# A change to a kernel

A Trainium2 kernel in raw Bass. Each change is traced through the code before it is run; then its result is given, and at the end why.

## The inputs

From the reference program:

~~~python
D_MODEL = 1024
BATCH = 1
SEQ = 512
DEPTH = 2
GRID_W = 64
CTX_LEN = 256
N_MIXERS = 4
RMS_EPS = 1e-6
D_FF = 4 * D_MODEL
GA_HEAD_DIM = 128
GA_N_HEADS = D_MODEL // GA_HEAD_DIM
GA_N_KV = 2
GA_GROUP = GA_N_HEADS // GA_N_KV
ROPE_THETA = 10000.0
Q_BLOCK = 128
HY_ORDER = 2
HY_SHORT = 3
HY_FILTER_HIDDEN = 64
HY_BANDS = 16
HY_EMB = 1 + 2 * HY_BANDS
HY_DECAY_SHORT = 0.3
HY_DECAY_LONG = 1.5
HY_TARGET = 1e-2
SSM_D_INNER = 2 * D_MODEL
SSM_HEAD_DIM = 64
SSM_N_HEADS = SSM_D_INNER // SSM_HEAD_DIM
SSM_GROUPS = 4
SSM_D_STATE = 128
SSM_CONV = 3
SSM_CHUNK = 128
SSM_GN = SSM_GROUPS * SSM_D_STATE
SSM_IN_DIM = 2 * SSM_D_INNER + 2 * SSM_GN + 2 * SSM_N_HEADS
NA_HEAD_DIM = 64
NA_N_HEADS = D_MODEL // NA_HEAD_DIM
NA_KH = 8
NA_KW = 16
kernel_name = 'hybrid_dit_interleaved_prefix_ctx'
~~~

The reference program's inputs, by name, type and shape:

~~~text
x: float32 [1, 512, 1024]
c: float32 [1, 1024]
ctx: float32 [1, 256, 1024]
c_ctx: float32 [1024]
ada_w: float32 [2, 1024, 6144]
ada_b: float32 [2, 6144]
norm_g: float32 [2, 4, 1024]
mlp_w1: float32 [2, 1024, 4096]
mlp_w2: float32 [2, 4096, 1024]
ga_w_in: float32 [1, 1024, 1536]
ga_q_gain: float32 [1, 128]
ga_k_gain: float32 [1, 128]
ga_w_out: float32 [1, 1024, 1024]
hy_w_in: float32 [1, 1024, 3072]
hy_conv_w: float32 [1, 3, 3072]
hy_conv_b: float32 [1, 3072]
hy_f_w1: float32 [1, 33, 64]
hy_f_b1: float32 [1, 64]
hy_f_w2: float32 [1, 64, 64]
hy_f_b2: float32 [1, 64]
hy_f_w3: float32 [1, 64, 4096]
hy_f_freq: float32 [1, 2, 64]
hy_skip: float32 [1, 2, 1024]
hy_w_out: float32 [1, 1024, 1024]
ssm_w_in: float32 [0, 1024, 5184]
ssm_conv_w: float32 [0, 3, 3072]
ssm_conv_b: float32 [0, 3072]
ssm_dt_bias: float32 [0, 2, 32]
ssm_a_log: float32 [0, 2, 32]
ssm_d: float32 [0, 32]
ssm_norm_g: float32 [0, 2048]
ssm_w_out: float32 [0, 2048, 1024]
na_w_in: float32 [0, 1024, 3072]
na_rpb: float32 [0, 16, 15, 31]
na_w_out: float32 [0, 1024, 1024]
~~~

## The kernel

This version passes the check below. Parts that the changes do not touch are left out, as marked.

~~~python
import math
from contextlib import ExitStack
import concourse.bass as bass
import concourse.mybir as mybir
import numpy as np
F32 = mybir.dt.float32
F32R = mybir.dt.float32r
ALU = mybir.AluOpType
ACT = mybir.ActivationFunctionType
AX = mybir.AxisListType
P = 128
D = 1024
KC = D // P
NT = 512
NC = 256
NK = NT + NC
KT = NK // P
HD = 128
NH = 8
NKV = 2
GROUP = NH // NKV
QT = NT // P
EPS = 1e-6
FH = 64
NFEAT = 33
GRID_W = 64
QUARTERS = 4
QKV_ORDER = (0, 1, 2, 3, 8, 9, 4, 5, 6, 7, 10, 11)
QKV_UNITS = len(QKV_ORDER)
UNIT_Q = [QKV_ORDER.index(h) for h in range(NH)]
UNIT_K = [QKV_ORDER.index(NH + g) for g in range(NKV)]
UNIT_V = [QKV_ORDER.index(NH + NKV + g) for g in range(NKV)]
OUT_UNITS = 8
MLP_UNITS = QUARTERS * 16
HY_UNITS = 24
U_QKV = 0
U_OUT0 = U_QKV + QKV_UNITS
U_MLP0 = U_OUT0 + OUT_UNITS
U_HY = U_MLP0 + MLP_UNITS
U_OUT1 = U_HY + HY_UNITS
U_MLP1 = U_OUT1 + OUT_UNITS
UNITS = U_MLP1 + MLP_UNITS
AHEAD = 3
ADA_START = [0, 16, 48, 96]
ADA_RING = 4
ADA_QUARTER = 48 // QUARTERS
C_G, C_AB, C_QG, C_KG = 0, 64, 160, 161
C_CW, C_CB, C_SK, C_F = 162, 234, 258, 274
NCOLS = 280
CE, CO, SE, SO, CEI, SEI = range(6)
TWO_PI_A = 6.28125
TWO_PI_B = float(np.float32(2 * math.pi - 6.28125))
TWO_PI_C = float(np.float32(2 * math.pi - 6.28125 - TWO_PI_B))
MAGIC = 12582912.0
def build(nc, xT, ctxT, cT, cols, wpack, apack, fw1, fw2, fw3, featsT, decay, tables, consts, ropes, fdram, out):
    with ExitStack() as ctx:
        def sb(name, shape, dt=F32, stack=ctx):
            return stack.enter_context(nc.sbuf_tensor(name, shape, dt))
        def sem(name):
            return ctx.enter_context(nc.semaphore(name))
# ... lines 61 to 73 left out
        S = sb("scratch", [P, 12, NT])
# ... lines 75 to 90 left out
        with ExitStack() as area:
            thi = sb("thi", [P, 6, NT], F32R, area)
            tlo = sb("tlo", [P, 6, NT], F32R, area)
            fs = sb("fs", [P, 12, NT], F32, area)
        with ExitStack() as area:
            khi = sb("khi", [P, NKV, NK], F32R, area)
# ... lines 97 to 119 left out
        AB = ctx.enter_context(nc.psum_tensor("bank01", [P, 2, NT], F32))
        B2 = ctx.enter_context(nc.psum_tensor("bank2", [P, NT], F32))
        B3 = ctx.enter_context(nc.psum_tensor("bank3", [P, NT], F32))
        SC = ctx.enter_context(nc.psum_tensor("bank45", [P, 2, NT], F32))
        SD = ctx.enter_context(nc.psum_tensor("bank67", [P, 2, NT], F32))
        SCD = (SC, SD)
        small_in = sem("small_in")
        x_in = sem("x_in")
        table_in = sem("table_in")
        w3_in = sem("w3_in")
        decay_in = [sem(f"decay_in{n}") for n in range(2)]
        ctx_in = sem("ctx_in")
        rope_in = sem("rope_in")
        table2_in = sem("table2_in")
        filt_in = sem("filt_in")
        filt_out = sem("filt_out")
        raw_in = [sem(f"raw_in{n}") for n in range(2)]
        arow_in = [sem(f"arow_in{n}") for n in range(ADA_RING)]
        ysq_done = sem("ysq_done")
        yss_done = sem("yss_done")
        x_out = sem("x_out")
        hi_done = sem("hi_done")
        lo_done = sem("lo_done")
        unit_done = sem("unit_done")
        evac_done = sem("evac_done")
        eps_set = sem("eps_set")
        silu_e = sem("silu_e")
        silu_done = sem("silu_done")
# ... lines 148 to 160 left out
        tlo_done = sem("tlo_done")
        gen_done = sem("gen_done")
        gen_used = sem("gen_used")
        w3_done = sem("w3_done")
# ... lines 165 to 168 left out
        fodd_done = sem("fodd_done")
        fout_done = sem("fout_done")
        xsq_done = sem("xsq_done")
        xss_done = sem("xss_done")
# ... lines 173 to 227 left out
        conv_done = sem("conv_done")
        z3_hi = sem("z3_hi")
        z3_lo = sem("z3_lo")
        own_act = sem("own_act")
        own_dve = sem("own_dve")
        own_pool = sem("own_pool")
        block = ctx.enter_context(nc.Block())
        FPAIR = ((hhi, hlo), (ghi, glo))
        FE = (fs[:, 8, :], fs[:, 9, :])
        FO = (fs[:, 10, :], S[:, 4, :])
        DEC = (fs[:, 11, :], S[:, 9, :])
        POOL_FROM = 4
        def halves_read(m):
            return 2 * POOL_FROM + 4 * (m - POOL_FROM + 1)
        GEN = (AB[:, 0, :], AB[:, 1, :], B2[:, :], B3[:, :])
        JOBS, turn = [], 0
        for u in range(QKV_UNITS):
            if u in UNIT_Q:
                h = UNIT_Q.index(u)
                JOBS.append((u, AB[:, u % 2, :], NT, turn, False, ghi[:, h, :], glo[:, h, :]))
            elif u in UNIT_K:
                g = UNIT_K.index(u)
                JOBS.append((u, SCD[g][:, 0, :], NT, turn, True, khi[:, g, 0:NT], klo[:, g, 0:NT]))
                JOBS.append((u, SCD[g][:, 1, 0:NC], NC, None, True, khi[:, g, NT:NK], klo[:, g, NT:NK]))
            turn += 1
        ROPE = [n for n, job in enumerate(JOBS) if job[3] is not None]
        SCORE = [b[:, :, :].rearrange("p a b -> p (a b)")[:, 0:NK] for b in SCD]
        CSQ = fs[:, 0:4, :].rearrange("p a (b n) -> p (a b) n", b=2)
        CRS = tap2[:, 0, 0:NC]
        CTX_STEPS = {1: range(3), 2: range(3, 6), 3: range(6, KC)}
        XH = [S[:, 4 + j % 4, :] for j in range(KC)]
        YC = [y[:, j, :] for j in range(KC)]
        PROB = [S[:, 2 * n:2 * n + 2, :].rearrange("p a b -> p (a b)")[:, 0:NK] for n in range(2)]
        FP, FP_, FQ, FQ_ = (araw[:, n // 2, n % 2 * NT:(n % 2 + 1) * NT] for n in range(4))
        UNIT_RAW = (es[:, 0, :], tap2[:, 0, :])
        UNIT_TAPS = (es[:, 1, :], tap2[:, 1, :])
        SPEC = (S[:, 10, :], es[:, 2, :], S[:, 11, :], S[:, 8, :])
        XC, XC_, XS, XS_ = (S[:, 8 + n, :] for n in range(4))
        def jobs_of(t):
            return [(n, job) for n, job in enumerate(JOBS) if job[0] == t]
        def split_first(t):
            return any(len(jobs_of(s)) > 1 for s in (t, t - 1, t - 2))
        NQ = NH * QT
        STAGES = [(0, 0), (0, 1), (1, 0), (1, 1)]
        BOUND = [(0, 1, 0, 2, 0, 24), (0, 3, 1, 0, 1, 0), (1, 1, 1, 2, 1, 24), (1, 3, None, None, None, None)]
        NORMS_BEFORE = 2
        FCOL = {n: C_F + n for n in range(4)}
        def f(ap):
            return ap.bitcast(F32)
        crow = S[:, 6:8, :].rearrange("p a b -> p (a b)")
        def arow_slot(a, k):
            if a < ADA_START[1]:
                return afirst[:, k, :]
            if k < 2:
                return araw[:, k, :]
            if a < 48:
                return S[:, 4 + 2 * k:6 + 2 * k, :].rearrange("p a b -> p (a b)")
            return amore[:, k - 2, :]
        def gcol(l, n, j):
            return gain[:, l, n, j:j + 1]
        def shift(l, t, j, v=0):
            return mods[:, 96 * v + 48 * l + t + j:96 * v + 48 * l + t + j + 1]
        class Own:
            def __init__(self, eng, s):
                self.eng, self.s, self.n = eng, s, 0
            def __call__(self, ins):
                self.wait(self.mark(ins))
            def mark(self, ins):
                self.n += 1
                ins.then_inc(self.s, 1)
                return self.n
            def wait(self, n):
                self.eng.wait_ge(self.s, n)
        def complex_product(own, op, t, c, s, fp, fq):
            m = own.mark(op(t, c, fp, ALU.mult))
            own.wait(m)
            m = own.mark(op(c, c, fq, ALU.mult))
            n = own.mark(op(fp, s, fp, ALU.mult))
            own.wait(m)
            m = own.mark(op(fq, s, fq, ALU.mult))
            own.wait(n)
            last = op(c, c, fp, ALU.add)
            return m, last
        @block.sync
        def _(sp):
# ... lines 313 to 317 left out
            sp.dma_start(S[0:FH, 10, FH:2 * FH], fw2).then_inc(small_in, 16)
            sp.dma_start(fs[0:FH, 0:8, :], fw3).then_inc(w3_in, 16)
            sp.dma_start(S[:, 0:6, :], tables).then_inc(table_in, 16)
            def load_decay(n):
                q, tt = divmod(n, 4)
                if n >= 2:
                    sp.wait_ge(gen_used, 2 * n - 2)
                sp.dma_start(DEC[n % 2], decay[q // 2, tt]).then_inc(decay_in[n % 2], 16)
            def load_ada(a):
                if ADA_RING <= a < 16:
                    sp.wait_ge(adal_done, a - ADA_RING + 1)
                sp.dma_start(arow_slot(a, a % ADA_RING), apack[a]).then_inc(arow_in[a % ADA_RING], 16)
            def load_unit(u, s):
                sp.wait_ge(hi_done, u - 1)
                sp.wait_ge(lo_done, u - 1)
                sp.dma_start(raw[:, s, :], wpack[u]).then_inc(raw_in[s], 16)
# ... lines 334 to 339 left out
            for q in range(5):
                for ft in range(2):
                    for n in (4 * q + 2 * ft + 2, 4 * q + 2 * ft + 3):
                        if n < 16:
                            load_decay(n)
                        if n + 2 < 16:
                            load_ada(n + 2)
                    if q == 0:
                        sp.dma_start(raw[:, ft, :], wpack[ft]).then_inc(raw_in[ft], 16)
                    else:
                        m = 2 * (q - 1) + ft
                        if m == 5:
                            sp.wait_ge(eo_lo, 32)
                            sp.dma_start(ctxs[:, :, :], ctxT).then_inc(ctx_in, 16)
                        if m == 7:
                            load_unit(2, 0)
                            load_unit(3, 1)
                        sp.wait_ge(fout_done, 4 * m + 4)
                        sp.dma_start(fdram[m], S[:, 0:4, :]).then_inc(filt_out, 16)
            def load_units(u0, u1):
                if u0 % 2:
                    load_unit(u0, 1)
                    u0 += 1
                with sp.Fori(0, (u1 - u0) // 2) as i:
                    for s in range(2):
                        load_unit(u0 + 2 * i + s, s)
                if u1 % 2:
                    load_unit(u1 - 1, 0)
            load_units(4, U_OUT0 + 5)
            sp.wait_ge(job_sin, len(ROPE))
            sp.wait_ge(job_cos, len(ROPE))
# ... lines 371 to 380 left out
            def load_quarter(q, last=False):
                for s in range(16):
                    load_unit(U_MLP0 + 5 + 16 * q + s, (s + 1) % 2)
                    if s < ADA_QUARTER - (ADA_RING if last else 0):
                        sp.wait_ge(asum1_done, ADA_QUARTER * q + s + 1)
                        sp.dma_start(arow_slot(48, s % ADA_RING),
                                     apack[48 + ADA_RING + ADA_QUARTER * q + s]).then_inc(arow_in[s % ADA_RING], 16)
            with sp.Fori(0, QUARTERS - 1) as q:
                load_quarter(q)
            load_quarter(QUARTERS - 1, last=True)
            load_units(U_HY + 5, UNITS)
            for j in range(KC):
                sp.wait_ge(x_done, 3 * KC + j + 1)
                sp.dma_start(out[j], x[:, j, :]).then_inc(x_out, 16)
            sp.wait_ge(filt_out, 8 * 16)
            sp.wait_ge(x_out, KC * 16)
        @block.gpsimd
        def _(pool):
            nc.gpsimd.memset(epst[:, :], EPS).then_inc(eps_set, 1)
            pool.dma_start(araw[:, :, 0:NT], ropes).then_inc(rope_in, 16)
            def x_squares(j):
                dst = S[:, 6 + (j == 0), :]
                ins = nc.gpsimd.tensor_tensor(dst, x[:, j, :], x[:, j, :], ALU.mult)
                if j:
                    own(ins)
                    ins = nc.gpsimd.tensor_tensor(S[:, 7, :], S[:, 7, :], S[:, 6, :], ALU.add)
                ins.then_inc(xsq_done, 1)
                pool.wait_ge(xsq_done, j + 1)
            own = Own(pool, own_pool)
            pool.wait_ge(crow_done, 4)
            for a in range(16):
                pool.wait_ge(arow_in[a % ADA_RING], 16 * (a // ADA_RING + 1))
                if a >= 2:
                    pool.wait_ge(asum_done, a - 1)
                nc.gpsimd.tensor_tensor(cdiag[:, a % 2, :], arow_slot(a, a % ADA_RING), crows[:, 1, :],
                                        ALU.mult).then_inc(amul_done, 1)
                if a == 4:
                    pool.wait_ge(x_in, 16)
                    pool.wait_ge(fmlp_done, 2)
                if 5 <= a < 5 + KC:
                    x_squares(a - 5)
            for m in range(POOL_FROM, 8):
                pool.wait_ge(fodd_done, halves_read(m))
                pool.wait_ge(filt_out, 16 * m)
                for n, (a, b, op) in enumerate(((tap2[:, 0, :], S[:, 10, :], ALU.add),
                                                (tap2[:, 0, :], S[:, 10, :], ALU.subtract),
                                                (tap2[:, 1, :], S[:, 11, :], ALU.add),
                                                (S[:, 11, :], tap2[:, 1, :], ALU.subtract))):
                    nc.gpsimd.tensor_tensor(S[:, n, :], a, b, op).then_inc(fout_done, 1)
            pool.wait_ge(rope_in, 16)
            PT = nc.gpsimd.tensor_tensor
            def lo_part(u):
                pool.wait_ge(hi_done, u + 1)
                PT(wlo[:, u % 4, :], raw[:, u % 2, :], f(whi[:, u % 4, :]), ALU.subtract).then_inc(lo_done, 1)
            pool.wait_ge(lo_done, AHEAD)
            for t in range(QKV_UNITS):
                lo_part(t + AHEAD)
                for n, job in jobs_of(t - 1):
                    if job[3] is not None:
                        r = job[3]
                        pool.wait_ge(job_qn, n + 1)
# ... lines 442 to 445 left out
            for a in range(16, 48):
                pool.wait_ge(arow_in[a % ADA_RING], 16 * (a // ADA_RING + 1))
                slot = arow_slot(a, a % ADA_RING)
                nc.gpsimd.tensor_tensor(slot, slot, crow, ALU.mult).then_inc(amul_done, 1)
            def y_squares(b):
                for j in range(KC):
                    if b == 0 and j in (0, 2, 4):
                        third = j // 2
                        if third:
                            pool.wait_ge(tlo_done, third + 1)
                        else:
                            pool.wait_ge(asum_done, 48)
                        pool.dma_start(S[:, 8:10, :], tables[:, 2 * third:2 * third + 2, :]).then_inc(table2_in, 16)
                    if b % 2 == 0:
                        pool.wait_ge(evac_done, (U_OUT0, U_OUT1)[b // 2] + j + 1)
                    else:
                        pool.wait_ge(y_done, b // 2 * 32 + 24 + j + 1)
                    dst = S[:, 10 + (j == 0), :]
                    ins = nc.gpsimd.tensor_tensor(dst, y[:, j, :], y[:, j, :], ALU.mult)
                    if 0 < j < KC - 1:
                        own(ins)
                        ins = nc.gpsimd.tensor_tensor(S[:, 11, :], S[:, 11, :], S[:, 10, :], ALU.add)
                    ins.then_inc(ysq_done, 1)
                    pool.wait_ge(ysq_done, b * KC + j + 1)
            def x_pairs(b):
                for i in range(KC // 2):
                    pool.wait_ge(sq_done, b * KC + 2 * i + 2)
                    nc.gpsimd.tensor_tensor(y[:, 2 * i, :], y[:, 2 * i, :], y[:, 2 * i + 1, :],
                                            ALU.add).then_inc(pair_done, 1)
            y_squares(0)
            x_pairs(0)
            pool.wait_ge(h_done, 3 * KC)
            nc.gpsimd.memset(y, 0.0).then_inc(y_zero, 1)
            pool.wait_ge(g_done, 32)
            y_squares(1)
            x_pairs(1)
            pool.wait_ge(asum1_done, 48)
            def load_spectrum(m):
                o, c = STAGES[m // 2]
                if m:
                    pool.wait_ge(filt_used, m)
                else:
                    pool.wait_ge(filt_out, 8 * 16)
                pool.dma_start(araw[:, :, :].rearrange("p a (b n) -> p (a b) n", b=2),
                               fdram[2 * (2 * c + o) + m % 2]).then_inc(filt_in, 16)
            def hy_prep(n):
                lo_part(U_HY + n + AHEAD)
            def mirrored(m):
                pool.wait_ge(filt_in, 16 * (m + 1))
                pool.wait_ge(spec_free, m + 1)
                e3 = es[:, 3, :]
                n, last = complex_product(own, PT, e3, XC_, XS_, FP_, FQ_)
                last.then_inc(mirror_done, 1)
                own.wait(n)
                PT(e3, e3, FQ_, ALU.subtract).then_inc(mirror_done, 1)
                pool.wait_ge(mirror_done, 2 * m + 2)
# ... lines 502 to 517 left out
            pool.wait_ge(h_done, 5 * KC)
            nc.gpsimd.memset(y, 0.0).then_inc(y_zero, 1)
            pool.wait_ge(g_done, 64)
            y_squares(3)
        @block.scalar
        def _(act):
            own = Own(act, own_act)
            A = nc.scalar.activation
            def prep(u, s, r):
                act.wait_ge(raw_in[r], (u - r) * 8 + 16)
                if not isinstance(u, int) or u >= 4:
                    act.wait_ge(unit_done, u - 3)
                A(whi[:, s, :], raw[:, r, :], ACT.Copy).then_inc(hi_done, 1)
            def operand_hi(k, hi, l, t, v, buf, js):
                for j in js:
                    act.wait_ge(ht_done, k * KC + j + 1)
                    A(hi[:, j, :], buf[j], ACT.Identity, bias=shift(l, t, j, v)).then_inc(hhi_done, 1)
# ... lines 535 to 545 left out
            def filter_his(n):
                q, tt = divmod(n, 4)
                hi = FPAIR[q % 2][0]
                if q >= 2:
                    act.wait_ge(fdft_done, 2 * (q - 1))
                if tt == 0:
                    act.wait_ge(row0_done, q + 1)
                else:
                    act.wait_ge(gen_used, 2 * n + 1)
                A(hi[:, tt, :], FE[n % 2], ACT.Copy).then_inc(eo_hi, 1)
                act.wait_ge(gen_used, 2 * n + 2)
                A(hi[:, 4 + tt, :], FO[n % 2], ACT.Copy).then_inc(eo_hi, 1)
                act.wait_ge(amul_done, n + 1)
                A(cdiag[:, n % 2, :], cdiag[:, n % 2, :], ACT.Copy,
                  accum_out=mods[:, 96 + n:97 + n]).then_inc(asum_done, 1)
            def filter_odds(m):
                act.wait_ge(fdft_done, m + 1)
                if m:
                    act.wait_ge(fout_done, 4 * m)
                A(S[:, 10, :], SC[:, 1, :], ACT.Copy).then_inc(fodd_done, 1)
                A(S[:, 11, :], SD[:, 1, :], ACT.Copy).then_inc(fodd_done, 1)
                if m >= POOL_FROM:
                    A(tap2[:, 0, :], SC[:, 0, :], ACT.Copy).then_inc(fodd_done, 1)
                    A(tap2[:, 1, :], SD[:, 0, :], ACT.Copy).then_inc(fodd_done, 1)
            for q in range(4):
                for ft in range(2):
                    filter_his(4 * q + 2 * ft)
                    filter_his(4 * q + 2 * ft + 1)
                    if q:
                        filter_odds(2 * (q - 1) + ft)
            act.wait_ge(eps_set, 1)
            act.wait_ge(xss_done, 1)
            A(S[:, 9, :], B2[:, :], ACT.Sqrt, scale=1.0 / D, bias=epst[:, 0:1]).then_inc(sd_done, 1)
            act.wait_ge(fdft_done, 6)
            operand_hi(0, hhi, 0, 0, 0, XH, range(2))
            filter_odds(6)
            operand_hi(0, hhi, 0, 0, 0, XH, range(2, KC))
            prep(0, 0, 0)
            prep(1, 1, 1)
            act.wait_ge(ctx_in, 16)
            act.wait_ge(gen_done, 32)
            A(CSQ, ctxs[:, :, :], ACT.Square).then_inc(csq_done, 1)
            filter_odds(7)
            def value_his(t):
                for n, (_, ps, w, r, key, hi, lo) in jobs_of(t):
                    act.wait_ge(job_full, n + 1)
                    A(hi, S[:, 10 + r % 2, :] if r is not None else S[:, 8 + n % 2, 0:w], ACT.Copy).then_inc(job_hi, 1)
            prep(2, 2, 0)
            for t in range(QKV_UNITS + 2):
# ... lines 595 to 606 left out
                if split_first(t):
                    value_his(t - 2)
                if t < QKV_UNITS:
                    act.wait_ge(unit_done, t + 1)
                if t in UNIT_V:
                    g = UNIT_V.index(t)
                    A(vt[:, g, :], SCORE[g], ACT.Copy).then_inc(evac_done, 1)
                for i, (n, (_, ps, w, r, key, hi, lo)) in enumerate(jobs_of(t)):
                    if n >= 2:
                        act.wait_ge(job_ss, n - 1)
                    A(S[:, 4 + n % 2, 0:w], ps, ACT.Square).then_inc(job_sq, 1)
                    if n == 0:
                        act.wait_ge(filt_out, 8 * 16)
                    if n >= 4:
                        act.wait_ge(job_lo, n - 3)
                    ins = A(S[:, n % 4, 0:w], ps, ACT.Copy)
                    if i + 1 < len(jobs_of(t)):
                        own(ins)
                    else:
                        ins.then_inc(evac_done, 1)
                if not split_first(t):
                    value_his(t - 2)
                if t - 1 in UNIT_V:
                    g = UNIT_V.index(t - 1)
                    act.wait_ge(vt_done, g + 1)
                    A(vhi[:, :, g, :].rearrange("p (a b) c -> p a b c", a=2),
                      AB[:, :, 0:3 * P].rearrange("p a (b c) -> p a b c", b=3), ACT.Copy).then_inc(vhi_done, 1)
            for n in range(NQ + 5):
                if n >= 6 and n % 2 == 0:
                    m = (n - 6) // 2
                    act.wait_ge(pv_done, m + 1)
# ... lines 638 to 664 left out
            def out_units(u0):
                for j in range(OUT_UNITS):
                    u = u0 + j
                    prep(u + AHEAD, (j + AHEAD) % 4, (j + AHEAD) % 2)
                    act.wait_ge(unit_done, u + 1)
                    A(y[:, j, :], AB[:, j % 2, :], ACT.Copy).then_inc(evac_done, 1)
                    if u0 == U_OUT0 and j in (1, 3, 5):
                        third = j // 2
                        act.wait_ge(table2_in, 16 * (third + 1))
                        A(t2hi[:, 2 * third:2 * third + 2, :], S[:, 8:10, :], ACT.Copy).then_inc(thi_done, 1)
# ... lines 675 to 687 left out
            def quarter(l, q, last=False):
                u0 = (U_MLP0, U_MLP1)[l] + 16 * q
                c0 = l * 32 + 8 * q
                for j in range(8):
                    prep(u0 + j + AHEAD, (j + AHEAD) % 4, (j + AHEAD) % 2)
                    act.wait_ge(unit_done, u0 + j + 1)
                    if j < 2:
                        if not isinstance(c0, int) or c0:
                            act.wait_ge(y_done, c0)
                            act.wait_ge(g_done, c0)
                    else:
                        act.wait_ge(g_done, c0 + j - 1)
                    A(S[:, 8 + j % 2, :], AB[:, j % 2, :], ACT.Relu).then_inc(evac_done, 1)
# ... lines 701 to 718 left out
            def hy_unit(n):
                u = U_HY + n
                act.wait_ge(unit_done, u + 1)
                if n >= 2:
                    act.wait_ge(tap_done, n - 1)
                A(UNIT_RAW[n % 2], AB[:, n % 2, :], ACT.Copy).then_inc(evac_done, 1)
                act.wait_ge(evac_done, u + 1)
                centre = y[:, n, :] if n < KC else UNIT_TAPS[n % 2]
                A(centre, UNIT_RAW[n % 2], ACT.Identity, scale=col[:, C_CW + 24 + n:C_CW + 25 + n],
                  bias=col[:, C_CB + n:C_CB + n + 1]).then_inc(centre_done, 1)
            def hy_prep(n):
                u = U_HY + n + AHEAD
                prep(u, u % 4, u % 2)
# ... lines 732 to 734 left out
            def z_hi(k):
                for tt in range(4):
                    act.wait_ge(zt_done, 4 * k + tt + 1)
                    A(zhi[:, tt, :], SCD[tt // 2][:, tt % 2, :], ACT.Copy).then_inc(zhi_done, 1)
            def skip(k):
                o, c = STAGES[k]
                for j in range(4 * c, 4 * c + 4):
                    A(y[:, j, :], y[:, j, :], ACT.Copy,
                      scale=col[:, C_SK + 8 * o + j:C_SK + 8 * o + j + 1]).then_inc(skip_done, 1)
            def odd_halves(m):
                act.wait_ge(dft_done, m + 1)
                if m:
                    act.wait_ge(spec_lo, 4 * m)
                A(S[:, 9, :], SC[:, 1, :], ACT.Copy).then_inc(odd_done, 1)
                A(S[:, 10, :], SD[:, 1, :], ACT.Copy).then_inc(odd_done, 1)
            def spectrum_hi(m):
                if m % 2 == 0 and m:
                    act.wait_ge(inv_done, 2 * m)
                for i, e in enumerate((0, 2, 1, 3)):
                    act.wait_ge(spec_full, 4 * m + i + 1)
                    A(ghi[:, 2 * e + m % 2, :], SPEC[e], ACT.Copy).then_inc(spec_hi, 1)
# ... lines 756 to 782 left out
            def z3_his(j):
                A(ghi[:, j, :], y[:, j, :], ACT.Copy).then_inc(z3_hi, 1)
# ... lines 785 to 800 left out
        def _(dve):
            own = Own(dve, own_dve)
            TT = nc.vector.tensor_tensor
            STT = nc.vector.scalar_tensor_tensor
            TS = nc.vector.tensor_scalar
            def prep(u, s, r):
                dve.wait_ge(hi_done, u + 1)
                TT(wlo[:, s, :], raw[:, r, :], f(whi[:, s, :]), ALU.subtract).then_inc(lo_done, 1)
            def inverse_root(nb, dst, w):
                dve.wait_ge(sd_done, nb + 1)
                nc.vector.reciprocal(dst[:, 0:w], dst[:, 0:w]).then_inc(rs_done, 1)
                dve.wait_ge(rs_done, nb + 1)
            def operand(k, src, buf, rs, gains, hi, lo, l, t, v, js):
                w = hi.shape[2]
                def lo_part(j):
                    dve.wait_ge(hhi_done, k * KC + j + 1)
                    STT(lo[:, j, :], buf[j], shift(l, t, j, v), f(hi[:, j, :]), ALU.add,
                        ALU.subtract).then_inc(h_done, 1)
                for j in js:
                    if k == 0 and j >= 4:
                        dve.wait_ge(h_done, j - 3)
                    STT(buf[j], src[:, j, :], gains[:, j:j + 1], rs[:, 0:w], ALU.mult,
                        ALU.mult).then_inc(ht_done, 1)
                    if j > js[0]:
                        lo_part(j - 1)
                lo_part(js[-1])
# ... lines 827 to 838 left out
                def scaled(dst, m, g, v=0):
                    return STT(dst, mods[:, 96 * v + 48 * l + 8 * m:96 * v + 48 * l + 8 * m + 8], 1.0, col[:, C_G + 8 * g:C_G + 8 * g + 8], ALU.add, ALU.mult)
                def gated(dst, m, g):
                    return TT(dst, mods[:, 48 * l + 8 * m:48 * l + 8 * m + 8], col[:, C_G + 8 * g:C_G + 8 * g + 8], ALU.mult)
# ... lines 843 to 863 left out
            dve.wait_ge(w3_in, 16)
            w3 = fs[0:FH, 0:8, :].rearrange("p (o d c) n -> p o d c n", o=2, d=2)
            for o in range(2):
                TT(w3[:, o, 0], w3[:, o, 0], w3[:, o, 1], ALU.add).then_inc(w3_done, 1)
# ... lines 868 to 885 left out
            def filter_tile(n):
                tt = n % 4
                dve.wait_ge(decay_in[n % 2], 16 * (n // 2 + 1))
                for d, dst in enumerate((FE[n % 2], FO[n % 2])):
                    dve.wait_ge(gen_done, 2 * n + d + 1)
                    if n >= 2:
                        dve.wait_ge(eo_lo, 2 * n - 3 + d)
# ... lines 893 to 899 left out
            def modulate_latent(a):
                dve.wait_ge(amul_done, a + 1)
                dve.wait_ge(arow_in[a % ADA_RING], 16 * (a // ADA_RING + 1))
                slot = arow_slot(a, a % ADA_RING)
                nc.vector.tensor_tensor_reduce(slot, slot, crows[:, 0, :], 1.0, 0.0, ALU.mult, ALU.add,
                                               mods[:, a:a + 1]).then_inc(adal_done, 1)
            def filter_los(n):
                q, tt = divmod(n, 4)
                hi, lo = FPAIR[q % 2]
                dve.wait_ge(eo_hi, 2 * n + 1)
                TT(lo[:, tt, :], FE[n % 2], f(hi[:, tt, :]), ALU.subtract).then_inc(eo_lo, 1)
                dve.wait_ge(eo_hi, 2 * n + 2)
                TT(lo[:, 4 + tt, :], FO[n % 2], f(hi[:, 4 + tt, :]), ALU.subtract).then_inc(eo_lo, 1)
            def filter_outs(m):
                dve.wait_ge(fodd_done, 2 * m + 2)
                if m:
                    dve.wait_ge(filt_out, 16 * m)
                TT(S[:, 0, :], SC[:, 0, :], S[:, 10, :], ALU.add).then_inc(fout_done, 1)
                TT(S[:, 1, :], SC[:, 0, :], S[:, 10, :], ALU.subtract).then_inc(fout_done, 1)
                TT(S[:, 2, :], SD[:, 0, :], S[:, 11, :], ALU.add).then_inc(fout_done, 1)
                TT(S[:, 3, :], S[:, 11, :], SD[:, 0, :], ALU.subtract).then_inc(fout_done, 1)
            for q in range(4):
                for ft in range(2):
                    n = 4 * q + 2 * ft
                    filter_tile(n)
                    filter_tile(n + 1)
                    filter_los(n)
                    modulate_latent(n)
                    filter_los(n + 1)
                    modulate_latent(n + 1)
                    if q and 2 * (q - 1) + ft < POOL_FROM:
                        filter_outs(2 * (q - 1) + ft)
            modulation(0)
            inverse_root(0, S[:, 9, :], NT)
            operand(0, x, XH, S[:, 9, :], gain[:, 0, 0, :], hhi, hlo, 0, 0, 0, range(KC))
            prep(0, 0, 0)
            prep(1, 1, 1)
            def value_lo(n, full, hi, lo):
                dve.wait_ge(job_hi, n + 1)
                TT(lo, full, f(hi), ALU.subtract).then_inc(job_lo, 1)
            prep(2, 2, 0)
            for t in range(QKV_UNITS + 2):
                if t == 1:
                    inverse_root(1, CRS, NC)
                if t in CTX_STEPS:
                    operand(1, ctxs, [ctxs[:, j, :] for j in range(KC)], CRS, gainc, chi, clo, 0, 0, 1, CTX_STEPS[t])
                for n, (_, ps, w, r, key, hi, lo) in jobs_of(t - 2):
                    if r is not None:
                        dve.wait_ge(rope_in, 16)
                        dve.wait_ge(job_rot, r + 1)
                        dve.wait_ge(job_qn, n + 1)
                        TT(S[:, n % 4, :], B3[:, :], araw[:, 1, 0:NT], ALU.mult).then_inc(job_sin, 1)
                        dve.wait_ge(job_sin, r + 1)
                        dve.wait_ge(job_cos, r + 1)
                        full = S[:, 10 + r % 2, :]
                        TT(full, full, S[:, n % 4, :], ALU.add).then_inc(job_full, 1)
                    else:
                        full = S[:, 8 + n % 2, 0:w]
                        dve.wait_ge(job_qn, n + 1)
# ... lines 959 to 961 left out
                for n, (_, ps, w, r, key, hi, lo) in jobs_of(t - 1):
# ... lines 963 to 965 left out
                    if n >= 2:
                        dve.wait_ge(job_lo, n - 1)
                    g = col[:, C_KG:C_KG + 1] if key else qg[:, 0:1]
                    STT(S[:, 8 + n % 2, 0:w], S[:, n % 4, 0:w], g, S[:, 6 + n % 2, 0:w], ALU.mult,
                        ALU.mult).then_inc(job_qn, 1)
# ... lines 971 to 983 left out
            def o_lo(m):
                dve.wait_ge(ohi_done, m + 1)
                cols_ = slice((m % 2) * 2 * P, (m % 2 + 1) * 2 * P)
                TT(hlo[:, m // 2, cols_], (B2, B3)[m % 2][:, 0:2 * P], f(hhi[:, m // 2, cols_]), ALU.subtract).then_inc(olo_done, 1)
            for n in range(NQ + 5):
# ... lines 989 to 1003 left out
                if n < NQ:
# ... lines 1005 to 1007 left out
                    nc.vector.tensor_reduce(out=nmax[:, n % 2:n % 2 + 1], in_=SCORE[n % 2], op=ALU.max,
                                            axis=AX.X, negate=True).then_inc(nmax_done, 1)
                if n >= 6 and n % 2 == 0:
                    o_lo((n - 6) // 2)
            modulation(1)
# ... lines 1013 to 1028 left out
            def quarter(l, q, last=False):
                u0 = (U_MLP0, U_MLP1)[l] + 16 * q
                c0 = l * 32 + 8 * q
                def modulate(s):
                    if l == 0 and s < ADA_QUARTER:
                        dve.wait_ge(arow_in[s % ADA_RING], 16 * (13 + 3 * q + s // ADA_RING))
                        slot = arow_slot(48, s % ADA_RING)
                        nc.vector.tensor_tensor_reduce(slot, slot, crow1[:, :], 1.0, 0.0, ALU.mult, ALU.add,
                                                       asum[:, s:s + 1]).then_inc(asum1_done, 1)
# ... lines 1038 to 1074 left out
            def hy_unit(n):
                dve.wait_ge(centre_done, n + 1)
                raw_unit = UNIT_RAW[n % 2]
                dst = y[:, n, :] if n < KC else UNIT_TAPS[n % 2]
                own(STT(dst[:, 1:NT], raw_unit[:, 0:NT - 1], col[:, C_CW + n:C_CW + n + 1], dst[:, 1:NT],
                        ALU.mult, ALU.add))
                ins = STT(dst[:, 0:NT - 1], raw_unit[:, 1:NT], col[:, C_CW + 48 + n:C_CW + 49 + n], dst[:, 0:NT - 1],
                          ALU.mult, ALU.add)
                if n >= KC:
                    own(ins)
                    ins = TT(y[:, n % KC, :], y[:, n % KC, :], dst, ALU.mult)
                ins.then_inc(tap_done, 1)
            def spectrum_sums(m):
                dve.wait_ge(odd_done, 2 * m + 2)
                if m:
                    dve.wait_ge(spec_lo, 4 * m)
                c = own.mark(TT(XC, SC[:, 0, :], XC_, ALU.add))
                s = own.mark(TT(XS_, XS, SD[:, 0, :], ALU.subtract))
                own.wait(c)
                c = own.mark(TT(XC_, SC[:, 0, :], XC_, ALU.subtract))
                own.wait(s)
                s = TT(XS, SD[:, 0, :], XS, ALU.add)
                own.wait(c)
                s.then_inc(spec_free, 1)
            def spectrum_products(m):
                dve.wait_ge(filt_in, 16 * (m + 1))
                dve.wait_ge(spec_free, m + 1)
                e2 = es[:, 2, :]
                n, last = complex_product(own, TT, e2, XC, XS, FP, FQ)
                k = own.mark(last)
                own.wait(n)
                TT(e2, e2, FQ, ALU.subtract).then_inc(filt_used, 1)
                own.wait(k)
                dve.wait_ge(filt_used, m + 1)
# ... lines 1109 to 1123 left out
            def z_los(k):
                for tt in range(4):
                    dve.wait_ge(zhi_done, 4 * k + tt + 1)
                    TT(zlo[:, tt, :], SCD[tt // 2][:, tt % 2, :], f(zhi[:, tt, :]), ALU.subtract).then_inc(zlo_done, 1)
            def conv(k, i):
                j = 4 * STAGES[k][1] + i
                dve.wait_ge(inv_done, 4 * k + i + 1)
                dve.wait_ge(skip_done, 4 * k + i + 1)
                v = y[:, j, :].rearrange("p (m two) -> p two m", two=2)
                STT(v, (B2, B3)[i % 2][:, :].rearrange("p (two m) -> p two m", two=2), 1.0 / 512, v,
                    ALU.mult, ALU.add).then_inc(conv_done, 1)
            def z3_los(j):
                dve.wait_ge(z3_hi, 2 * (j % 4) + j // 4 + 1)
                TT(glo[:, j, :], y[:, j, :], f(ghi[:, j, :]), ALU.subtract).then_inc(z3_lo, 1)
# ... lines 1138 to 1180 left out
        def _(pe):
            mm = nc.tensor.matmul
            def mm3(o, lh, ll, rh, rl, first, last):
                mm(o, lh, rh, start=first, stop=False)
                mm(o, lh, rl, start=False, stop=False)
                return mm(o, ll, rh, start=False, stop=last)
            def unit_ready(u):
                pe.wait_ge(hi_done, u + 1)
                pe.wait_ge(lo_done, u + 1)
                if not isinstance(u, int) or u >= 2:
                    pe.wait_ge(evac_done, u - 1)
            def unit(u, s, o, hi, lo, chunk_ready=None):
                unit_ready(u)
                for k in range(KC):
                    if chunk_ready:
                        chunk_ready(k)
                    w = slice(k * P, (k + 1) * P)
                    ins = mm3(o, whi[:, s, w], wlo[:, s, w], hi[:, k, :], lo[:, k, :], k == 0, k == KC - 1)
                return ins
# ... lines 1200 to 1212 left out
            def filter_tile(n):
                q, tt = divmod(n, 4)
                for d in range(2):
                    i = 2 * n + d
                    if i >= 4:
                        pe.wait_ge(gen_used, i - 3)
                    mm(GEN[i % 4], S[0:FH, 8, tt * P:(tt + 1) * P], fs[0:FH, (2 * (q % 2) + d) * 2 + q // 2, :],
                       start=True, stop=True).then_inc(gen_done, 1)
            def filter_dft(m):
                q, ft = divmod(m, 2)
# ... lines 1223 to 1227 left out
                elif m:
                    pe.wait_ge(fout_done, 4 * m)
                else:
                    pe.wait_ge(crow_done, 4)
# ... lines 1232 to 1249 left out
            for t in range(QKV_UNITS + 2):
                if t in UNIT_Q:
                    unit(t, t % 4, AB[:, t % 2, :], hhi, hlo,
                         (lambda k: pe.wait_ge(h_done, k + 1)) if t == 0 else None).then_inc(unit_done, 1)
                    if t == 0:
                        pe.wait_ge(csq_done, 1)
# ... lines 1256 to 1258 left out
                elif t < QKV_UNITS:
# ... lines 1260 to 1264 left out
                    unit(t, t % 4, ps[:, 1, 0:NC], chi, clo,
                         (lambda k: pe.wait_ge(h_done, KC + k + 1)) if first else None).then_inc(unit_done, 1)
                if t - 1 in UNIT_V:
                    g = UNIT_V.index(t - 1)
# ... lines 1269 to 1288 left out
            def prob_values(m):
                pe.wait_ge(plo_done, 4 * m + 4)
                if m >= 2:
                    pe.wait_ge(olo_done, m - 1)
                g = m // 2 // GROUP
                for kt in range(KT):
                    ins = mm3((B2, B3)[m % 2][:, 0:2 * P], vhi[:, kt, g, :], vlo[:, kt, g, :],
                              phi[:, m % 2, kt, :], plo[:, m % 2, kt, :], kt == 0, kt == KT - 1)
                ins.then_inc(pv_done, 1)
# ... lines 1298 to 1340 left out
            def out_units(u0, hi, lo, ready):
                with pe.Fori(0, OUT_UNITS // 4) as i:
                    for s in range(4):
                        unit(u0 + 4 * i + s, s, AB[:, s % 2, :], hi, lo,
                             ready if s == 0 else None).then_inc(unit_done, 1)
            def quarter(l, q):
                u0 = (U_MLP0, U_MLP1)[l] + 16 * q
                c0 = l * 32 + 8 * q
                for j in range(8):
                    unit(u0 + j, j % 4, AB[:, j % 2, :], hhi, hlo,
                         (lambda k: pe.wait_ge(h_done, (2 + 2 * l) * KC + k + 1)) if j == 0 else None
                         ).then_inc(unit_done, 1)
                for j in range(8):
                    unit(u0 + 8 + j, j % 4, AB[:, j % 2, :], ghi, glo,
                         (lambda k: pe.wait_ge(g_done, c0 + k + 1)) if j == 0 else None).then_inc(unit_done, 1)
            pe.wait_ge(plo_done, 2 * NQ)
            out_units(U_OUT0, hhi, hlo, lambda k: pe.wait_ge(olo_done, NQ // 2))
# ... lines 1358 to 1361 left out
            def hy_unit(n):
                u = U_HY + n
                unit(u, u % 4, AB[:, n % 2, :], hhi, hlo,
                     (lambda k: pe.wait_ge(h_done, 3 * KC + k + 1)) if n == 0 else None).then_inc(unit_done, 1)
            for n in range(4):
                hy_unit(n)
            def transposes(k):
                if k:
                    pe.wait_ge(spec_free, 2 * k)
                for i in range(4):
                    pe.wait_ge(tap_done, 4 * k + i + 1)
                    for tt in range(4):
                        at = tt // 2 + 256 * (tt % 2)
                        ins = nc.tensor.transpose(SCD[tt // 2][:, tt % 2, i * P:(i + 1) * P],
                                                  y[:, 4 * STAGES[k][1] + i, at:at + 255:2], ident)
                        if i == 3:
                            ins.then_inc(zt_done, 1)
            def forward(k, ft):
                if ft == 0:
                    pe.wait_ge(zlo_done, 4 * k + 4)
# ... lines 1382 to 1432 left out
def even_first(n):
    return np.concatenate([np.arange(0, n, 2), np.arange(1, n, 2)])
# ... lines 1435 to 1465 left out
def units_of(w):
    n = w.shape[1] // P
    return w.reshape(KC, P, n, P).transpose(2, 1, 0, 3).reshape(n, P, D)
def kernel(**inputs):
# ... lines 1470 to 1473 left out
    def mlp_units(l):
        w1, w2 = a["mlp_w1"][l], a["mlp_w2"][l]
        parts = []
        for q in range(QUARTERS):
            parts += [units_of(w1[:, q * D:(q + 1) * D]), units_of(w2[q * D:(q + 1) * D])]
        return parts
# ... lines 1480 to 1483 left out
    def chunks(v):
        return v.reshape(-1, P).T
# ... lines 1486 to 1507 left out
    args = [nc.dram_tensor(f"in_{k}", v.shape, F32, kind="ExternalInput").ap() for k, v in arrays.items()]
    args.append(nc.dram_tensor("spectra", [8, P, 4, NT], F32, kind="Internal").ap())
    args.append(nc.dram_tensor("outT", [KC, P, NT], F32, kind="ExternalOutput").ap())
# ... lines 1511 to 1515 left out
~~~

## The check

Each version is built for the chip and then run in the instruction-level simulator with its race detector on. The run must end, and the outputs must be finite and agree with the reference within bounds. A version can fail by a data race, a semaphore race, a deadlock, NaN or inf, wrong values, a read of memory that it has not written, or a refusal by the build. The simulator fills memory that was never written with NaN and refuses most reads of bytes that still belong to an earlier tile.

## Change 1, to the kernel above

~~~diff
--- before.py
+++ after.py
@@ -237,6 +237,7 @@
         FO = (fs[:, 10, :], S[:, 4, :])
         DEC = (fs[:, 11, :], S[:, 9, :])
         POOL_FROM = 4
+        FOUT = [fs[:, 4:8, :] if m in (5, 7) else S[:, 0:4, :] for m in range(8)]
         def halves_read(m):
             return 2 * POOL_FROM + 4 * (m - POOL_FROM + 1)
         GEN = (AB[:, 0, :], AB[:, 1, :], B2[:, :], B3[:, :])
@@ -355,7 +356,7 @@
                             load_unit(2, 0)
                             load_unit(3, 1)
                         sp.wait_ge(fout_done, 4 * m + 4)
-                        sp.dma_start(fdram[m], S[:, 0:4, :]).then_inc(filt_out, 16)
+                        sp.dma_start(fdram[m], FOUT[m]).then_inc(filt_out, 16)
             def load_units(u0, u1):
                 if u0 % 2:
                     load_unit(u0, 1)
@@ -421,12 +422,14 @@
                     x_squares(a - 5)
             for m in range(POOL_FROM, 8):
                 pool.wait_ge(fodd_done, halves_read(m))
-                pool.wait_ge(filt_out, 16 * m)
+                pool.wait_ge(filt_out, 16 * (m if m <= 4 else m - 1))
+                if m == 5:
+                    pool.wait_ge(gen_done, 32)
                 for n, (a, b, op) in enumerate(((tap2[:, 0, :], S[:, 10, :], ALU.add),
                                                 (tap2[:, 0, :], S[:, 10, :], ALU.subtract),
                                                 (tap2[:, 1, :], S[:, 11, :], ALU.add),
                                                 (S[:, 11, :], tap2[:, 1, :], ALU.subtract))):
-                    nc.gpsimd.tensor_tensor(S[:, n, :], a, b, op).then_inc(fout_done, 1)
+                    nc.gpsimd.tensor_tensor(FOUT[m][:, n, :], a, b, op).then_inc(fout_done, 1)
             pool.wait_ge(rope_in, 16)
             PT = nc.gpsimd.tensor_tensor
             def lo_part(u):
@@ -571,11 +574,12 @@
                 for ft in range(2):
                     filter_his(4 * q + 2 * ft)
                     filter_his(4 * q + 2 * ft + 1)
-                    if q:
+                    if q and (q, ft) != (3, 1):
                         filter_odds(2 * (q - 1) + ft)
             act.wait_ge(eps_set, 1)
             act.wait_ge(xss_done, 1)
             A(S[:, 9, :], B2[:, :], ACT.Sqrt, scale=1.0 / D, bias=epst[:, 0:1]).then_inc(sd_done, 1)
+            filter_odds(5)
             act.wait_ge(fdft_done, 6)
             operand_hi(0, hhi, 0, 0, 0, XH, range(2))
             filter_odds(6)
@@ -616,7 +620,7 @@
                         act.wait_ge(job_ss, n - 1)
                     A(S[:, 4 + n % 2, 0:w], ps, ACT.Square).then_inc(job_sq, 1)
                     if n == 0:
-                        act.wait_ge(filt_out, 8 * 16)
+                        act.wait_ge(filt_out, 7 * 16)
                     if n >= 4:
                         act.wait_ge(job_lo, n - 3)
                     ins = A(S[:, n % 4, 0:w], ps, ACT.Copy)
@@ -941,6 +945,7 @@
             for t in range(QKV_UNITS + 2):
                 if t == 1:
                     inverse_root(1, CRS, NC)
+                    dve.wait_ge(filt_out, 8 * 16)
                 if t in CTX_STEPS:
                     operand(1, ctxs, [ctxs[:, j, :] for j in range(KC)], CRS, gainc, chi, clo, 0, 0, 1, CTX_STEPS[t])
                 for n, (_, ps, w, r, key, hi, lo) in jobs_of(t - 2):
~~~

### Trace

1. The hunks, in order.
- `FOUT`: for m = 5 and 7 the output buffer becomes `fs[:, 4:8, :]`; otherwise it stays `S[:, 0:4, :]`.
- SP: the store to `fdram[m]` reads `FOUT[m]`. It still adds 16 to `filt_out`.
- Pool: the waits for m = 4, 5, 6, 7 become 64, 64, 80, 96 (before: 64, 80, 96, 112). At m = 5 there is a new wait `gen_done` 32. The outputs go to `FOUT[m][:, n, :]`.
- Scalar: `filter_odds(5)` moves from the (3,1) trip to after the Sqrt into `S[:, 9, :]`.
- Scalar job 0: its `filt_out` wait drops from 128 to 112.
- Vector at t = 1: a new wait for `filt_out` 128 before `operand(1, ...)`.

2. Shapes and operands. `fs` is [P, 12, NT] F32, so `fs[:, 4:8, :]` is [P, 4, NT], which matches `fdram[m]` of [P, 4, NT]. `FOUT[m][:, n, :]` with n in 0..3 is [P, NT], an SBUF destination for GpSimd, and its sources `tap2` and `S` are also in SBUF. No new space is taken. This is legal on the printed shapes.

3. Do the bytes of `fs[:, 4:8, :]` still have a reader when Pool writes them at m = 5? They hold part of `w3`, which the Tensor engine reads in `filter_tile` as `fs[0:FH, (2 * (q % 2) + d) * 2 + q // 2, :]`. Those matmuls post `gen_done`: 16 tiles times 2 give 32. Pool waits for 32 before its first write there. `FE` and `FO` use planes 8 to 10, `DEC` plane 11, and `CSQ` planes 0 to 3. The wait on `gen_done` closes this one.

4. Does the second area reuse those bytes? `fs` starts 24 KiB into the first area, after `thi` and `tlo`, so planes 4 to 7 lie at 32 to 40 KiB. `khi` takes the first 6 KiB of the second area. The tensors in between are left out, `chi`, `clo` and `ctxs` among the candidates. The new Vector wait for 128 precedes the first `operand(1, ...)`, which writes `chi` and `clo` through `ht_done` and `hhi_done`. Whether `ctxs` lands there is in omitted lines.

5. Does the move of `filter_odds(5)` stall? Sqrt needs `xss_done`, whose place in the Tensor queue is in omitted lines. Pool's squares for it run at a = 5..12, before the loop over m, and depend on nothing from m = 5. `filter_odds(5)` waits for `fdft_done` 6 and `fout_done` 20. The latter comes from Pool's m = 4, fed by `filter_odds(4)` at (3,0), still ahead of Sqrt. No cycle shows in the printed lines. If DFT 6 stood before the xss matmul there would be one, but that cannot be decided here.

6. Does the Vector wait for 128 stall? It needs store 7, hence Pool m = 7, hence Scalar's `filter_odds(7)`, which precedes the QKV loop. That call needs `fout_done` 28 from Pool m = 6. Vector has already issued `operand(0)` and the three preps by then. Nothing printed in this chain needs t = 1 of Vector.

7. Counts on `filt_out`. Before the change, Pool waited for 16·m before writing output m, and SP issues store m only after `fout_done` 4m + 4. So store m could not be issued until store m-1 had finished: one store in flight at a time, and every threshold had one meaning. After the change:
- m = 4: Pool waits for 64; stores 0..3 are complete. Pool writes S, `fout_done` reaches 20, and SP issues store 4.
- m = 5: Pool waits for 64, which is already met. It does not wait for store 4. It writes `fs[:, 4:8, :]`, `fout_done` reaches 24, and SP issues store 5.
- m = 6: Pool waits for 80, meant as "store 4 has finished reading S[:, 0:4, :]", then overwrites S.

8. Is store 4 complete before store 5 is issued, by some other path? Between them SP executes `sp.wait_ge(eo_lo, 32)`, the `ctxs` load and `sp.wait_ge(fout_done, 24)`. `eo_lo` comes from Vector subtractions and `fout_done` from Pool. Scalar's `filter_odds(5)` waits for `fout_done` 20, which shows that Pool finished writing, not that the store finished. The added `gen_done` 32 concerns matmuls. No printed wait on this path observes store 4's increment.

9. So stores 4 and 5 can be in flight together, both adding to `filt_out`. Does being on one queue help? The Trainium skill's DMA page says that completion is not FIFO per issuing engine, and that two DMAs in flight sharing one semaphore let a wait for the earlier one pass on the later one's early engine increments. From 64, say 10 increments of store 4 and 6 of store 5 give 80. Pool then overwrites `S[:, 0, :]` while store 4 may still read it. The value 80 can be met by different increments.

10. The same at the next thresholds. Pool m = 6 waits for 80, then SP issues store 6 while store 5 may be in flight. Pool m = 7 waits for 96, meaning stores up to 5, and that can be met partly by store 6 before it overwrites `fs[:, 4:8, :]`. Store 7 may follow while store 6 is in flight, so Scalar's 112 before `A(S[:, n % 4, 0:w], ps, ACT.Copy)` is mixed as well. The wait for 128 is a full total and is unambiguous.

11. What else did Scalar's old 128 cover? It also implied Pool m = 7 had finished reading `tap2`. `CRS` is `tap2[:, 0, 0:NC]`, rewritten around t = 1. With 112 that implication is gone on Scalar. Vector's `inverse_root(1, CRS, NC)` even precedes its new wait. Any other ordering would be in omitted lines, so this stays a possible second fault.

12. Weighing. The shared count on `filt_out` follows wholly from printed lines. It is first met at Pool's wait for 80, where stores 4 and 5 are unordered. The buffer overlap behind it is a data race that exists only through that ambiguous wait. The `CRS` question and the Tensor order are undecided. The forecast is that the race detector objects to `filt_out`: a semaphore race. A pass would require same-queue stores to be taken as completing in order.

Verdict before the run: it fails with a semaphore race (chance of passing: 20 in 100).

### Result

The version failed with a semaphore race.

~~~text
SemaphoreRace: Pool (I-771) waits for semaphore $110 filt_out >= 80, which can be met by SP (I-131) (incremented it to 80) and also by SP (I-135) (incremented it to 96): on hardware the wait may pass after either.
~~~

## Trying a fix

Steps 8 to 10 found it: SP (I-131) is store 4, SP (I-135) store 5, and Pool (I-771) is the wait for 80 at m = 6. SP must order its stores; both buffers remain. Step 11's possible `tap2` gap gets a wait on Scalar too.

~~~diff
--- before.py
+++ after.py
@@ -357,4 +357,6 @@
                             load_unit(3, 1)
                         sp.wait_ge(fout_done, 4 * m + 4)
+                        if m > POOL_FROM:
+                            sp.wait_ge(filt_out, 16 * m)
                         sp.dma_start(fdram[m], FOUT[m]).then_inc(filt_out, 16)
             def load_units(u0, u1):
@@ -622,4 +624,5 @@
                     if n == 0:
                         act.wait_ge(filt_out, 7 * 16)
+                        act.wait_ge(fout_done, 32)
                     if n >= 4:
                         act.wait_ge(job_lo, n - 3)
~~~

Before stores 5, 6 and 7 SP waits for 80, 96 and 112, so each later increment follows those that Pool's and Scalar's waits count. Pool can still write the other buffer during a store. `fout_done` 32 is the full total and orders Pool's last `tap2` reads before a later Scalar write of `CRS`. Neither wait closes a printed cycle. What remains is the left-out layout behind `fs[:, 4:8, :]` and the left-out place of the write to `CRS`. Chance of passing: 83 in 100.

The patched version passed the check.

The pass confirms that ordering stores 5, 6 and 7 on SP cures the race; the patched version was not run on a chip. Pool still fills the other buffer during a store, but two stores no longer overlap. "SP must order its stores" is too strong: one semaphore per buffer would do too. The `fout_done` 32 wait rests on the left-out write of `CRS`; the patched version's pass does not show its need.

## Why change 1 failed

The rule comes from the message and from the Trainium skill's DMA page: two DMAs in flight must not share a semaphore when a wait has to tell them apart. Before the change, each writer's wait for `16 * m` kept SP from issuing store m before store m-1 had finished.

A chip can be harmed too (not run): Pool may overwrite `S[:, 0:4, :]` while store 4 still reads it, which corrupts `fdram[4]`.

The trace in hindsight. Steps 7 to 9 decided it: Pool's wait at m = 5 is already met at 64, and nothing printed between the two stores observes store 4. The ambiguity of step 10, at the waits for 96 and 112, has the same source, and SP's new waits remove it as well.

Steps 4, 5 and 11 rested on left-out lines. The patched version keeps the moved `filter_odds(5)` and the planes of `fs`, so its pass settles, for the check only, the doubts over Tensor order and reuse of the bytes. It does not settle step 11: with the wait for `fout_done` 32 in place, the pass does not show whether `CRS` had another ordering.

To carry over. When a store gets a second buffer so that two DMAs may be in flight, recount every wait on their shared semaphore. A threshold still names the stores it means only if every increment it does not count is ordered after the wait or after the increments it counts, and one queue alone does not give that order.
